# A change to a kernel

A Trainium2 kernel in raw Bass. Each change is traced through the code before it is run; then its result is given, and at the end why.

## The inputs

From the reference program:

~~~python
D_MODEL = 1024
BATCH = 1
SEQ = 256
DEPTH = 2
DEC_BATCH = 8
DEC_SEQ = 1
PAST_LEN = 2048
PAGE_SIZE = 128
HEAD_DIM = 64
MIX_WIDTH = D_MODEL
X_HEADS = 4
X_WIDTH = X_HEADS * HEAD_DIM
TOK_WIDTH = MIX_WIDTH - X_WIDTH
N_MEM = 256
M_HEADS = 8
M_HEAD_DIM = TOK_WIDTH // M_HEADS
CONV_W = 4
MLSTM_CHUNK = 64
N_Q = TOK_WIDTH // HEAD_DIM
N_KV = 4
GROUP = N_Q // N_KV
KV_WIDTH = N_KV * HEAD_DIM
CMP_STRIDE = 16
CMP_LEN = 2 * CMP_STRIDE
SLC_BLOCK = 64
N_SEL = 16
WINDOW = 512
Q_BLOCK = 128
D_FF = 2816
N_EXPERTS = 8
TOP_K = 2
E_FF = 7 * D_MODEL // 4
N_A = (DEPTH + 1) // 2
N_B = DEPTH // 2
A_IN = 4 * TOK_WIDTH + 2 * M_HEADS + X_WIDTH
B_IN = TOK_WIDTH + 6 * KV_WIDTH + 3 * N_Q + X_WIDTH
RMS_EPS = 1e-6
NEG = -1e30
BIG = 1e9
kernel_name = 'hybrid_mlstm_nsa_memory_decoder_step'
~~~

The reference program's inputs, by name, type and shape:

~~~text
x_prompt: float32 [1, 256, 1024]
x_sample: float32 [8, 1, 1024]
cache_mem_k: float32 [2, 8, 256, 4, 64]
cache_mem_v: float32 [2, 8, 256, 4, 64]
state_mlstm_C: float32 [1, 8, 8, 96, 96]
state_mlstm_n: float32 [1, 8, 8, 96]
state_mlstm_m: float32 [1, 8, 8]
state_mlstm_conv: float32 [1, 8, 3, 1536]
cache_nsa: float32 [1, 160, 128, 4, 4, 64]
cache_nsa_win: float32 [1, 8, 512, 2, 4, 64]
page_table: int32 [8, 16]
mem_prompt: float32 [1, 256, 1024]
norm_mix: float32 [2, 1024]
norm_mem: float32 [2, 1024]
norm_ffn: float32 [2, 1024]
norm_final: float32 [1024]
w_mem_kv: float32 [2, 1024, 512]
w_in_a: float32 [1, 1024, 3344]
b_gate_a: float32 [1, 16]
conv_a: float32 [1, 4, 1536]
head_norm_a: float32 [1, 768]
w_in_b: float32 [1, 1024, 2596]
b_gate_b: float32 [1, 36]
w_cmp1: float32 [1, 2, 2048, 64]
w_cmp2: float32 [1, 2, 64, 64]
pe_cmp: float32 [1, 2, 32, 64]
w_out: float32 [2, 1024, 1024]
w_ffn_gu: float32 [1, 1024, 5632]
w_ffn_d: float32 [1, 2816, 1024]
w_router: float32 [1, 1024, 8]
w_moe_gu: float32 [1, 8, 1024, 3584]
w_moe_d: float32 [1, 8, 1792, 1024]
~~~

## The kernel

This version passes the check below. Parts that the changes do not touch are left out, as marked.

~~~python
from contextlib import ExitStack
import numpy as np
import concourse.bass as bass
from concourse import mybir
F32 = mybir.dt.float32
F32R = mybir.dt.float32r
I32 = mybir.dt.int32
ALU = mybir.AluOpType
ACT = mybir.ActivationFunctionType
AX = mybir.AxisListType
P = 128
D = 1024
KT = D // P
TP, TS = 256, 8
NT = TP + TS
HD = 64
MH, MD = 8, 96
TOK = MH * MD
NQ, NKV, GRP = 12, 4, 3
# ... lines 20 to 32 left out
FAR = 1e30
SLOPES = [float(np.float32(2.0) ** np.float32(-8.0 * (h + 1) / NQ)) for h in range(NQ)]
RING = 3
SLOT = 4096
SHARED = {
# ... lines 38 to 40 left out
                ("kd_mm", 8), ("kn_mm", 2), ("ms_pt1", 1), ("om_mm", 6), ("pct", 1), ("ur_mm", 6), ("xr_mm", 3)),
    "once_mm": (("mkT_mm0", 1), ("gb_mm", 1), ("hn_mm", 1), ("hn_bc", 8), ("ms_o0", 1), ("mkT_mm1", 1), ("ms_o1", 1), ("qr_mm", 1),
                ("pc_s0", 1), ("pc_t", 1), ("pc_o", 1), ("im", 1), ("oc_mm", 1), ("cm_t", 1), ("cm_b", 1), ("cm_o", 1),
                ("rt", 1), ("cum", 1)),
    "proj_ev": (("woa_ev", 8), ("bq_ev", 6), ("bkv_ev", 9), ("wob_ev", 8)),
    "turn_ev": (("set_ev", 17), ("cvo_ev", 4), ("kd_ev", 8), ("kn_ev", 2), ("om_ev", 6), ("ur_lo", 6)),
    "once_dve": tuple((n, 1) for n in (
        "pre0", "mt_s", "bd0", "qk_done", "n_s", "bd", "hsq", "ms_q0", "ms_d0", "ms_p0", "ms_pte0", "mixm0", "u_split0",
        "bg_ev", "ms_q1", "ms_d1", "ms_p1", "ms_pte1", "mixm1", "qr_ev", "pc_d0", "pc_w", "pc_oe", "q12", "pc_d",
        "pc_p", "pc_s", "imp", "pct_ev", "sel", "oc_ev", "pz0", "cm_d", "cm_f", "cm_g", "mixT", "ur_0", "rank", "rt_d", "y_at",
        "m_ex", "f_acc0", "f_acc1", "f_rc0", "f_y0", "f_rc1", "f_y1", "f_acc2", "f_rc2", "f_y2")),
    "copied": (("qk_ev", 16), ("v_ev", 6), ("o_ev", 8)),
    "unit_mm": (("ff_mm", 30), ("m_pe", 288)),
    "parts": (("ff_sp", 30), ("m_sp", 288)),
    "hidden": (("ff_h", 22), ("m_h", 48)),
    "gated": (("ff_si", 22), ("m_si", 48)),
    "once_act": (("ms_e0", 1), ("gates", 3), ("ms_e1", 1), ("pc_e0", 1), ("pc_te", 1), ("pc_e", 1),
# ... lines 58 to 67 left out
GUC, GUJ, GUK = 448, 4, 2
DOWNK = (1, 2, 2, 2, 2, 2, 2, 1)
# ... lines 70 to 73 left out
TURNS = ((0, 4), (4, 3), (7, 4), (11, 3))
POOLED = ()
def low_count(e, c):
    pooled = sum(x <= c for x in POOLED)
    if c in POOLED:
# ... lines 79 to 86 stand in the diff
    def add(name, a):
        a = np.asarray(a, np.float32).reshape(P, -1)
        CONSTS[name] = (sum(c.shape[1] for c in cols), a.shape[1])
        cols.append(a)
    add("ident", np.eye(P))
# ... lines 92 to 101 left out
    for h in range(NQ):
        g[h, h // GRP] = 1
# ... lines 104 to 107 left out
    first = np.zeros((P, 1, 33, 33))
    first[:] = (np.arange(33)[None, :] < np.arange(33)[:, None])
    add("lower", first)
    add("count", np.broadcast_to(np.arange(P) + 1, (P, P)))
    add("first", np.broadcast_to(P * np.arange(NE), (P, NE)))
# ... lines 113 to 121 left out
def _cmp_prompt_arrays():
# ... lines 123 to 125 left out
    bias = -np.where(d >= 0, d, FAR) * np.array(SLOPES)[:, None]
    return np.ascontiguousarray(np.stack([bias, d >= 0], 1).reshape(P, -1).astype(np.float32))
# ... lines 128 to 132 left out
def bc(ap, axis, n):
    v = ap.unsqueeze(axis)
    shape = list(v.shape)
    shape[axis] = n
    return v.broadcast_to(tuple(shape))
def chunk_list(I):
# ... lines 139 to 151 left out
    for m in range(4):
        sl = slice(256 * m, 256 * m + 256)
# ... lines 154 to 178 left out
def build(nc, I, O):
    ctx = ExitStack()
    with ctx:
# ... lines 182 to 189 left out
        def S(name):
            name = STAGE.get(name, (name,))[0]
            if name not in sems:
                sems[name] = ctx.enter_context(nc.semaphore(name))
            return sems[name]
        def done(name, n=1):
            sem, before = STAGE.get(name, (name, 0))
            return S(sem), before + n
        bank = [ctx.enter_context(nc.psum_tensor(f"bank{i}", [P, 512], F32)) for i in range(8)]
# ... lines 199 to 226 left out
        small = sb("small", [P, 512])
# ... lines 228 to 383 left out
        q12 = area(P, TS, NKV, NQ)[HD:P]
        qblk = area(P, TS, 2, 32)
# ... lines 386 to 390 left out
        vcp = area(P, NKV, HD)
        kcp2 = area(P, NKV, 16)
# ... lines 393 to 396 left out
        gp = area(P, 2, 36)
        qT = area(P, 6, NT)
# ... lines 399 to 414 left out
        pT = area(P, 2, 4, P)
        cmpt = area(P, 2, 2, NQ, 16)
# ... lines 417 to 422 left out
        hs = area(P, 2, 512)
        hs, kc = hs[0:HD], hs[HD:P]
# ... lines 425 to 436 left out
        qrow = area(TS, TOK)
# ... lines 438 to 440 left out
        pcT3 = area(96, 8, P)
        assert place() <= v_place + TS * 256
        top[0] = pc_place
        scp = area(P, 2, NQ, 32)
# ... lines 445 to 452 left out
        oP = sq.rearrange("p k n -> p (k n)")[:, 0:2 * TOK].rearrange("p (i c) -> p i c", i=2)
# ... lines 454 to 491 left out
            def link(ins, name=None, signal=True):
                if not signal:
                    return
                s = name or own
                counts[s] = counts.get(s, 0) + 1
                ins.then_inc(S(s), 1)
                eng.wait_ge(*done(s, counts[s]))
# ... lines 499 to 565 left out
        def mem_attend(pe, mm, tr, L, between=None):
            pm, pmT, mks, mvs, mksT, xqz, pms, pmsT = MEMPLACES[L]
            o = 8 * L
            def scores(n):
# ... lines 570 to 574 left out
            def turn(n):
# ... lines 576 to 581 left out
            def values(n):
# ... lines 583 to 680 left out
        def mem_attend_act(act, link, f, L):
# ... lines 682 to 690 left out
            for b in range(TS):
# ... lines 692 to 694 left out
                link(f(mksT[:, b % 2, :], bank[b % 2][:, :], ACT.Copy), "ms_k")
            act.wait_ge(*done(f"ms_d{L}"))
            link(f(pms, pms, ACT.Exp), f"ms_e{L}")
        def layer_b_pe(pe, mm, tr, got, norm):
# ... lines 699 to 741 left out
            for n in range(8):
                br, g = n // 4, n % 4
                if n >= 2:
                    pe.wait_ge(*done("kd_ev", n - 1))
                for t in range(2):
                    m = tr(bank[n % 2][0:HD, P * t:P * t + P], kvP[:, t, 2 + 2 * br, HD * g:HD * g + HD], P)
                m.then_inc(S("kd_mm"), 1)
            pe.wait_ge(*done("bg_ev"))
# ... lines 750 to 752 left out
            for c in range(2):
                for i in range(CST):
                    m = mm(bank[4][0:HD, c:c + 1], w1[:, c, i % 8, i // 8, :], pec[:, c, i:i + 1], i == 0, i == CST - 1)
            m.then_inc(S("kn_mm"), 1)
            pe.wait_ge(*done("kn_ev", 2))
            mem_attend(pe, mm, tr, 1)
            pe.wait_ge(*done("mixm1"))
            for t in range(6):
# ... lines 761 to 794 stand in the diff
                i = n % 2
                pe.wait_ge(S("p_e"), n + 1)
                if n:
                    pe.wait_ge(S("p_te"), n)
                for br in range(2):
                    for t in range(i + 1):
                        m = tr(bank[6][:, TP * br + P * t:TP * br + P * t + P], sc[:, n % 3, br, P * t:P * t + P], P)
                m.then_inc(S("p_t"), 1)
            def values(n):
# ... lines 804 to 817 stand in the diff
                    turn_weights(PROMPT["turn"][s])
                if s in PROMPT["values"]:
                    values(PROMPT["values"][s])
            compress_pe(pe, mm, tr, prompt)
            compress_keys(pe, mm, TS)
            pe.wait_ge(S("p_oe"), 2 * NQ)
            compress_values(pe, mm, TS)
            for j in range(6):
                if j >= 2:
                    pe.wait_ge(*done("om_ev", j - 1))
                for i in range(2):
                    m = tr(bank[j % 2][:, P * i:P * i + P], oP[:, i, P * j:P * j + P], P)
                m.then_inc(S("om_mm"), 1)
                if j == 1:
                    compress_scores(pe, mm, TS)
            pe.wait_ge(*done("om_ev", 6))
            pe.wait_ge(*done("pc_p"))
            for i in range(2):
                m = mm(bank[i][0:NKV, 0:4 * NCMP], grp[0:NQ, :], pc[:, 4 * i:4 * i + 4, 0:NCMP])
# ... lines 837 to 847 left out
            def turn(n):
                b, c, j, keys = key_rows(n)
# ... lines 850 to 855 left out
                for r in range(4):
                    m = tr(bank[n % 2][:, P * r:P * r + P], keys[:, r, :], P)
                m.then_inc(S("kt_t"), 1)
            def scores_s(b):
                for j in range(2):
# ... lines 861 to 863 left out
                    for c in range(4):
                        m = mm(bank[2 + b % 2][32 * c:32 * c + 32, :], qblk[:, b, j, :],
# ... lines 866 to 870 left out
                for j in range(2):
                    for r in range(4):
                        m = mm(bank[4 + b % 2][32 * r:32 * r + 32, 0:P], qblk[:, b, j, :],
# ... lines 874 to 978 left out
            def turn_hidden(e, g):
                first, n = TURNS[g]
# ... lines 981 to 983 left out
                for t in range(n):
                    m = tr(bank[6 + g % 2][:, P * t:P * t + P], h_e[:, P * (first + t):P * (first + t) + P], P)
                m.then_inc(S("m_tr"), 1)
            def block_of(e, more):
                pe.wait_ge(S("m_ul"), e + 1)
                for c in range(4 * GUJ):
# ... lines 990 to 995 left out
                    high, low, halves = unit_high(c), unit_low(c), (slice(0, GUC), slice(GUC, 2 * GUC))
# ... lines 997 to 1015 left out
                for c in range(4 * GUJ, UNITS):
                    first, n = DOWN0[c - 4 * GUJ], DOWNK[c - 4 * GUJ]
                    for g in (2, 3):
                        if first <= TURNS[g][0] < first + n:
# ... lines 1020 to 1022 left out
                    for i in range(n):
                        k, halves = first + i, (slice(0, 512), slice(512, D))
# ... lines 1025 to 1040 left out
            for i in range(3):
                rows = P if i < 2 else TS
                for k in range(KT):
                    m = tr(bank[(0, 2, 6)[i] + k // 4][0:rows, P * (k % 4):P * (k % 4) + P], xT[:, k, P * i:P * i + rows], P)
                m.then_inc(S("xr_mm"), 1)
# ... lines 1046 to 1052 stand in the diff
            return t // 16 + 1, t // 8 % 2, t // 4 % 2
        def flat(t):
            return xts[(t // 4) % 3]
        def piece(t, o, r):
            q, j = t // 2 % 2, t % 2
            src = bank[t % 2][HD * o:HD * o + HD, :].rearrange("p (n i r) -> p r i n", i=8, r=2)[:, r, :, :]
            dst = flat(t)[HD * r:HD * r + HD, :].rearrange("p (i g n) -> p i g n", i=8, g=NKV)
            return dst[:, :, 2 * j + o, 32 * q:32 * q + 32], src
        def piece0(n, o, r):
            kd, j = n // 2, n % 2
            src = bank[n % 2][HD * o:HD * o + HD, 0:TP].rearrange("p (n i r) -> p r i n", i=8, r=2)[:, r, :, :]
            dst = xt0[HD * r:HD * r + HD, kd, :].rearrange("p (i g n) -> p i g n", i=8, g=NKV)
            return dst[:, :, 2 * j + o, :], src
        def pair(kd, i):
            return w1[:, kd, i, :, :].rearrange("p a e -> p (a e)")
        def compress_prompt_pe(pe, mm, tr):
            for n in range(4):
                kd, j = n // 2, n % 2
                if n >= 2:
                    for part in range(2):
                        pe.wait_ge(S(f"xe{part}"), n - 1)
# ... lines 1074 to 1079 stand in the diff
                for i in range(8):
                    m = mm(acc(0, kd)[:, 0:64], pair(kd, i), xt0[:, kd, 64 * i:64 * i + 64], i == 0, i == 7)
                m.then_inc(S("cm"), 1)
        def compress_pe(pe, mm, tr, beside):
            def turn(t):
                c, h, kd = phase(t)
# ... lines 1086 to 1090 left out
                for n in range(4):
                    a = 256 * kd + P * j
                    m = tr(bank[t % 2][:, P * n:P * n + P], gat[:, h, 4 * q + n, a:a + P], P)
                m.then_inc(S("ct"), 1)
            def mul(t):
                c, h, kd = phase(t)
# ... lines 1097 to 1110 stand in the diff
                    mul(t - LATE)
                c, n = t // 16, t % 16
                if c and n == 10:
                    compress_keys(pe, mm, c)
                if c and n == 13:
                    compress_values(pe, mm, c)
# ... lines 1117 to 1130 stand in the diff
        def compress_values(pe, mm, c):
            nv = segments(c) - 1
            pe.wait_ge(S("kce"), c + 1)
            for r in range(1 if c else GRP):
                for g in range(NKV):
                    m = mm(bank[7][32 * r:32 * r + nv, HD * g:HD * g + HD], hs[:, 1, nv * g:nv * g + nv], w2[:, 1, :])
            m.then_inc(S("vv2"), 1)
        def compress_scores(pe, mm, c):
            b = c - 1
            pe.wait_ge(S("kve"), c + 1)
            if c == 1:
                pe.wait_ge(*done("q12"))
            for g in range(NKV):
                m = mm(bank[7][0:NQ, 256:256 + NCMP], q12[:, b, g, :],
                       kc[:, c % 2, NCMP * g:NCMP * g + NCMP], g == 0, g == NKV - 1)
            m.then_inc(S("cs_mm"), 1)
        def compress_add(dve, link, V, c, kd):
            ns = segments(c)
            nv, W = ns - 1, NKV * ns
            dve.wait_ge(S("hb"), 2 * c + kd + 1)
            if c:
                dve.wait_ge(S("vv2"), c)
            o = hs[:, kd, 0:NKV * nv].rearrange("p (g n) -> p g n", g=NKV)
            link(V.tensor_tensor(o, acc(c, kd)[0:HD, 0:W].rearrange("p (g n) -> p g n", g=NKV)[:, :, 0:nv],
                                 hb[:, kd, 0:W].rearrange("p (g n) -> p g n", g=NKV)[:, :, 1:ns], ALU.add), "hs")
        def compress_prompt_dve(dve, link, V):
            for n in range(4):
# ... lines 1158 to 1172 stand in the diff
                if c and n == 12:
                    compress_keys_dve(dve, link, V, c)
                if c and n == 15:
                    compress_values_dve(dve, link, V, c)
# ... lines 1177 to 1184 stand in the diff
            dve.wait_ge(S("kv2"), c + 1)
            if c == 0:
                k4 = bank[7][0:HD, 0:NKV * nv].rearrange("p (g n) -> p g n", g=NKV)
                link(V.tensor_copy(kcp2[0:HD, :, 0:nv], k4))
                link(V.tensor_copy(kcp2[HD:P, :, 0:nv], k4), "kce")
            else:
                if c >= 3:
                    dve.wait_ge(S("cs_mm"), c - 2)
                link(V.tensor_copy(kc[:, c % 2, 0:NKV * nv], bank[7][0:HD, 0:NKV * nv]), "kce")
        def compress_values_dve(dve, link, V, c):
            nv = segments(c) - 1
            dve.wait_ge(S("vv2"), c + 1)
            if c == 0:
                for r in range(GRP):
                    a = slice(32 * r, 32 * r + nv)
                    link(V.tensor_copy(vcp[a, :, :].rearrange("p g d -> p (g d)"), bank[7][a, 0:256]), "kve", r == GRP - 1)
            else:
                link(V.tensor_copy(vcmp[0:nv, c - 1, :], bank[7][0:nv, 0:256]), "kve")
        def compress_scores_dve(dve, link, V, c):
            dve.wait_ge(S("cs_mm"), c)
            link(V.scalar_tensor_tensor(pc[:, c - 1, 0:NCMP], d12b[:, 0:NCMP], nsl[0:NQ, :],
                                        bank[7][0:NQ, 256:256 + NCMP], ALU.mult, ALU.add), "cse")
        def compress_second(act, link, f, c, kd):
            W = NKV * segments(c)
            act.wait_ge(S("cm"), 2 + 16 * (c - 1) + 12 + 4 * kd if c else kd + 1)
            if c:
                act.wait_ge(S("hs"), 2 * c)
            link(f(hb[:, kd, 0:W], acc(c, kd)[HD:P, 0:W], ACT.Copy), "hb")
        def compress_prompt_act(act, link, f):
            for n in range(4):
# ... lines 1215 to 1236 stand in the diff
            for kd in range(2):
                act.wait_ge(S("hs"), 2 * c + kd + 1)
                o = hs[:, kd, 0:NKV * nv]
                link(f(o, o, ACT.Gelu_apprx_tanh, bias=hconst[:, kd:kd + 1]), "ge" if kd else None)
        def layer_b_dve(dve, link, V, norm):
# ... lines 1242 to 1245 left out
            for t in range(6):
                dve.wait_ge(*done("bq_mm", t + 1))
                link(V.tensor_scalar(qT[:, t, :], bank[t % 2][:, 0:NT], HD ** -0.5, None, ALU.mult), "bq_ev")
            mem_turn_dve(dve, link, V, 1)
            for n in range(9):
# ... lines 1251 to 1253 left out
                src = bank[2 + i][0:(P if i < 2 else TS), :].rearrange("p (a d) -> p a d", a=2)
                link(V.tensor_copy(dst, src), "bkv_ev")
            dve.wait_ge(*done("bg_mm", 1))
            dve.wait_ge(S("ld_gbb"), 32)
            for i in range(2):
                link(V.tensor_tensor(gp[:, i, :], bank[2 + i][:, 0:36], gbp, ALU.add))
            link(V.tensor_tensor(g8, bank[2][0:TS, 64:100], gbp[0:TS, :], ALU.add))
            link(V.tensor_tensor(g12, bank[4][0:NQ, 0:3 * TS].rearrange("p (c b) -> p c b", c=3), bc(gb12, 2, TS), ALU.add), "bg_ev")
            dve.wait_ge(*done("bg_mm", 3))
            link(V.tensor_scalar(xq[:, 0, :], bank[5][:, 0:NT], HD ** -0.5, None, ALU.mult))
            link(V.tensor_scalar(xq[:, 1, :], bank[6][:, 0:NT], HD ** -0.5, None, ALU.mult))
            for n in range(8):
                dve.wait_ge(*done("kd_mm", n + 1))
                link(V.tensor_copy(kdup[0:HD, n // 4, n % 4, :], bank[n % 2][0:HD, 0:TP]), signal=False)
                link(V.tensor_copy(kdup[HD:P, n // 4, n % 4, :], bank[n % 2][0:HD, 0:TP]), "kd_ev")
            dve.wait_ge(*done("kn_mm", 1))
            link(V.tensor_copy(pec.rearrange("p a b -> p (a b)"), bank[3][:, 0:32]), "kn_ev")
            dve.wait_ge(*done("kn_mm", 2))
            link(V.tensor_copy(hconst, bank[4][0:HD, 0:2]), "kn_ev")
            mem_attend_dve(dve, link, V, 1)
# ... lines 1274 to 1313 stand in the diff
                link(V.tensor_copy(q12[:, :, g, h], src))
                link(V.tensor_copy(qblk[64 * (g % 2):64 * (g % 2) + 64, :, g // 2, h], src), "q12" if h == NQ - 1 else None)
            def score(n):
                h, i = n // 2, n % 2
                nk, b0 = P * (i + 1), 128 + 8 * (n % 4)
# ... lines 1319 to 1321 left out
                link(V.scalar_tensor_tensor(sc[:, n % 3, :, 0:nk], bc(dist[:, i, 0:nk], 1, 2), -SLOPES[h],
                                            bank[5][:, :].rearrange("p (a k) -> p a k", a=2)[:, :, 0:nk], ALU.mult, ALU.add), "ps")
                link(V.tensor_reduce(small[:, b0:b0 + 2], sc[:, n % 3, :, 0:nk], AX.X, ALU.max, negate=True), "p_mx")
            def weigh(n):
                h, i = n // 2, n % 2
                s2 = small[:, 128 + 8 * (n % 4) + 2:128 + 8 * (n % 4) + 4]
                dve.wait_ge(S("p_e"), n + 1)
                link(V.reciprocal(s2, s2))
                link(V.tensor_tensor(s2, s2, gp[:, i, NQ + h:36:NQ], ALU.mult))
            def out(n):
                h, i = n // 2, n % 2
                b0 = 128 + 8 * (n % 4)
# ... lines 1334 to 1344 stand in the diff
                    weigh(PROMPT["weigh"][s])
                if s in PROMPT["out"]:
                    out(PROMPT["out"][s])
            dve.wait_ge(S("ld_d12"), 32)
            compress_dve(dve, link, V, prompt)
            compress_keys_dve(dve, link, V, TS)
            compress_values_dve(dve, link, V, TS)
            for j in range(6):
                dve.wait_ge(*done("om_mm", j + 1))
                link(V.tensor_copy(mixT[:, j, 0:TP], bank[j % 2][:, 0:TP]), "om_ev")
                if j == 1:
                    compress_scores_dve(dve, link, V, TS)
            mx, p_ = small[0:NQ, 160:168], pc[:, :, 0:NCMP]
            link(V.tensor_reduce(mx, p_, AX.X, ALU.max))
            link(V.tensor_tensor(p_, p_, bc(mx, 2, NCMP), ALU.subtract), "pc_d")
            dve.wait_ge(*done("pc_e"))
            link(V.tensor_reduce(mx, p_, AX.X, ALU.add))
            link(V.reciprocal(mx, mx))
# ... lines 1363 to 1365 left out
            for i in range(2):
                link(V.tensor_copy(psum4[:, 4 * i:4 * i + 4, 0:NCMP],
                                   bank[i][0:NKV, 0:4 * NCMP].rearrange("p (b n) -> p b n", b=4)))
            link(V.memset(imp, 1e9))
            mid = imp[:, :, 1:31]
            link(V.tensor_reduce(mid, psum4[:, :, 3:123].rearrange("p b (j w) -> p b j w", w=4), AX.X, ALU.add))
# ... lines 1372 to 1380 left out
            link(V.tensor_reduce(sel32, rank, AX.X, ALU.add))
# ... lines 1382 to 1385 left out
            def softmax_s(b):
# ... lines 1387 to 1396 left out
                link(V.tensor_reduce(mneg4[:, 0, b:b + 1], s_[:, 0:512], AX.X, ALU.max, negate=True))
                link(V.tensor_reduce(mneg4[:, 1, b:b + 1], s_[:, 512:512 + P], AX.X, ALU.max, negate=True), "s_mx")
# ... lines 1399 to 1413 left out
            link(V.tensor_reduce(m8, mall.rearrange("p (r c h) -> p r h c", r=2, c=4), AX.X, ALU.min))
# ... lines 1415 to 1440 left out
            def low_part(c, e):
# ... lines 1442 to 1446 left out
                V.tensor_tensor(unit_low(c), unit_slot(c), unit_high(c), ALU.subtract).then_inc(S("m_sp"), 1)
# ... lines 1448 to 1493 left out
            link(V.tensor_tensor(sl1[:, 1, :, :], place_, bc(C("first"), 1, 3), ALU.add))
# ... lines 1495 to 1504 left out
            def low_u(n):
                dve.wait_ge(S("m_copies"), 2 * n)
                for q in range(2):
                    ins = V.tensor_tensor(ub[:, 1, 4 * q:4 * q + 4, :].rearrange("p k n -> p (k n)"), bank[q][:, :],
                                          ub[:, 0, 4 * q:4 * q + 4, :].rearrange("p k n -> p (k n)"), ALU.subtract)
                ins.then_inc(S("m_ul"), 1)
            def low_hidden(e, g):
                first, n = TURNS[g]
                dve.wait_ge(S("m_th"), e * GUJ + (g + 1))
                V.tensor_tensor(hT_e[:, 1, first:first + n, :].rearrange("p k n -> p (k n)"), bank[6 + g % 2][:, 0:P * n],
                                hT_e[:, 0, first:first + n, :].rearrange("p k n -> p (k n)"), ALU.subtract).then_inc(S("m_tl"), 1)
# ... lines 1516 to 1539 left out
            link(V.tensor_reduce(w2s, slot2, AX.X, ALU.add))
            link(V.tensor_tensor(ws1, w2s[:, 0, :], w2s[:, 1, :], ALU.add))
            link(V.reciprocal(ws1, ws1))
# ... lines 1543 to 1552 left out
            def scale_y(i):
# ... lines 1554 to 1557 left out
                link(V.reciprocal(r, r), f"f_rc{i}")
# ... lines 1559 to 1568 left out
        def layer_b_act(act, link, f, root):
            root(3, NT)
            act.wait_ge(*done("bg_ev"))
            link(f(gp, gp, ACT.Sigmoid), "gates")
            link(f(g12, g12, ACT.Sigmoid), "gates")
# ... lines 1574 to 1586 stand in the diff
                act.wait_ge(S("p_mx"), n + 1)
                for br in range(2):
                    s_ = sc[:, n % 3, br, 0:nk]
                    link(f(s_, s_, ACT.Exp, bias=small[:, b0 + br:b0 + 1 + br], accum_out=small[:, b0 + 2 + br:b0 + 3 + br]),
                         "p_e" if br else None)
            def turned(n):
                nk = P * (n % 2 + 1)
                act.wait_ge(S("p_t"), n + 1)
                if n >= 2:
                    act.wait_ge(S("p_o"), n - 1)
# ... lines 1597 to 1602 stand in the diff
                    turned(PROMPT["turned"][s])
            compress_act(act, link, f, prompt)
            compress_gelu(act, link, f, TS)
            act.wait_ge(*done("pc_d"))
            link(f(pc[:, :, 0:NCMP], pc[:, :, 0:NCMP], ACT.Exp), "pc_e")
            def weights(b):
                act.wait_ge(S("s_mx"), b + 1)
                for r, (a, z) in enumerate(((0, 512), (512, 512 + P))):
                    link(f(s4[:, b % 2, a:z], s4[:, b % 2, a:z], ACT.Exp, bias=mneg4[:, r, b:b + 1], accum_out=sum4[:, r, b:b + 1]),
                         "s_e" if r else None)
            for n in range(10 * TS):
                b, c, j, keys = key_rows(n)
                act.wait_ge(S("kt_t"), n + 1)
                link(f(keys, bank[n % 2][:, :].rearrange("p (r n) -> p r n", r=4), ACT.Copy), "kt_e")
# ... lines 1617 to 1620 left out
            link(f(ex8, ex8, ACT.Exp), "cm_e")
            def high_part(c, e):
# ... lines 1623 to 1625 left out
                f(unit_high(c), unit_slot(c), ACT.Copy).then_inc(S("m_hi"), 1)
# ... lines 1627 to 1631 left out
            for n in range(6):
                i, cols = n // 2, slice(512 * (n % 2), 512 * (n % 2) + 512)
                b_ = bank[(4, 5, 0, 1, 6, 7)[n]]
                act.wait_ge(*done("ur_mm", n + 1))
                link(f(urow[:, 0, i, cols] if i < 2 else urow2[0:TS, cols], b_[0:(P if i < 2 else TS), :], ACT.Copy), "ur_hi")
            act.wait_ge(*done("rt_d"))
            link(f(lg[:, :, 1, :], lg[:, :, 1, :], ACT.Exp), "rt_e")
            link(f(silu_e[:, 0, 0:1], rstd[:, 0:1], ACT.Copy), "m_y")
            def block_rows(n):
                act.wait_ge(S("m_rows"), 2 * n - 1)
                for q in range(2):
                    ins = f(u_blk[:, 512 * q:512 * q + 512], bank[q][:, :], ACT.Copy)
                ins.then_inc(S("m_copies"), 1)
            def high_u(n):
                act.wait_ge(S("m_rows"), 2 * n)
                for q in range(2):
                    ins = f(ub[:, 0, 4 * q:4 * q + 4, :].rearrange("p k n -> p (k n)"), bank[q][:, :], ACT.Copy)
                ins.then_inc(S("m_copies"), 1)
            def high_hidden(e, g):
                first, n = TURNS[g]
                act.wait_ge(S("m_tr"), e * GUJ + (g + 1))
                f(hT_e[:, 0, first:first + n, :].rearrange("p k n -> p (k n)"), bank[6 + g % 2][:, 0:P * n], ACT.Copy).then_inc(S("m_th"), 1)
# ... lines 1654 to 1696 left out
        def layer_b_pool(pool, load, store):
# ... lines 1698 to 1721 left out
            pool.wait_ge(*done("mixm1"))
# ... lines 1723 to 1736 left out
            def low_pooled(e):
                for c in POOLED:
                    pool.wait_ge(S("m_hi"), e * UNITS + c + 1)
                    nc.gpsimd.tensor_tensor(unit_low(c), unit_slot(c), unit_high(c), ALU.subtract).then_inc(S("m_sq"), 1)
# ... lines 1741 to 1770 left out
        def moe_load(sp):
            def load(c, e):
                s = c % USLOTS
                if c < 4 * GUJ:
                    half, u, part = c // 8, c // 4 % 2, c % 4
                    a = EFF * u + 2 * GUC * half
                    src = I["w_moe_gu"][0, e].rearrange("(k p) c -> p k c", p=P)[:, GUK * part:GUK * part + GUK, a:a + 2 * GUC]
                else:
                    first, n = DOWN0[c - 4 * GUJ], DOWNK[c - 4 * GUJ]
                    src = I["w_moe_d"][0, e].rearrange("(k p) c -> p k c", p=P)[:, first:first + n, :]
                sp.dma_start(unit_slot(c), src).then_inc(S(f"mw{s}"), 16)
# ... lines 1782 to 1817 left out
        def _(sp):
# ... lines 1819 to 1843 left out
            for b in range(TS):
                numbers = page_numbers(b)
                for half in range(2):
                    if b:
                        sp.wait_ge(S("ct"), 4 + 16 * (b - 1) + 8 * half + 8)
# ... lines 1849 to 1851 left out
            for half in range(2):
                sp.wait_ge(S("ct"), 4 + 16 * (TS - 1) + 8 * half + 8)
# ... lines 1854 to 1856 left out
            sp.wait_ge(S("p_oe"), 2 * NQ)
# ... lines 1858 to 1867 left out
            for c in range(4):
                sp.dma_start(sel4[32 * c:32 * c + NQ, :, :].rearrange("p b j -> p (b j)"),
                             bc(scr_sel[c], 1, GRP)).then_inc(S("ld_sel"), 16)
# ... lines 1871 to 1879 left out
        def _(pe):
# ... lines 1881 to 1884 left out
            def mm(out, lhsT, rhs, first=True, last=True, **kw_):
                return nc.tensor.matmul(out, lhsT, rhs, start=first, stop=last, **kw_)
            def tr(out, in_, n):
                return nc.tensor.transpose(out, in_, ident[0:n, 0:n])
# ... lines 1889 to 1990 left out
            def scores(h):
# ... lines 1992 to 2027 left out
            for n in range(2 * MH):
                h, half = n // 2, n % 2
                pe.wait_ge(S("kd"), h + 1)
# ... lines 2031 to 2090 left out
        def _(dve):
# ... lines 2092 to 2192 left out
            def weigh(h):
# ... lines 2194 to 2235 left out
                link(V.tensor_tensor(qdiag[:, h % 2, :, :], bc(qks[:, h, :], 1, TS), bc(d8, 2, MD), ALU.mult), "kd")
# ... lines 2237 to 2280 left out
            def piece(n):
                name = f"gu{n // 2}" if n < DFF // P else f"dn{n - DFF // P}"
                s_, loaded = ring_at.at[name]
                dve.wait_ge(S(f"w_in{s_}"), loaded)
                if n < DFF // P:
                    c0 = (n % 2) * P
                    split(V, link, "ff_sp", by_gu(name)[:, :, c0:c0 + P], whi[:, n % 2, 0:2 * KT, :],
                          by_gu(name, ring_r)[:, :, c0:c0 + P])
                else:
                    split(V, link, "ff_sp", by_dn(name), whi[:, n % 2, :, :], by_dn(name, ring_r))
# ... lines 2291 to 2310 left out
            def f(out, in_, fn, **kw_):
                return nc.scalar.activation(out, in_, fn, **kw_)
# ... lines 2313 to 2369 left out
        def _(pool):
            def load(name, dst, src, **kw_):
                pool.dma_start(dst, src, **kw_).then_inc(S(name), 16)
            stores, named = [0], {}
            def store(dst, src, name="stored"):
                pool.dma_start(dst, src).then_inc(S(name), 16)
# ... lines 2376 to 2423 left out
def kernel(**inputs):
# ... lines 2425 to 2431 left out
    for name, a in laid.items():
        a = np.ascontiguousarray(a)
        arrays[f"in_{name}"] = a
        I[name] = nc.dram_tensor(f"in_{name}", a.shape, mybir.dt.from_np(a.dtype), kind="ExternalInput").ap()
# ... lines 2436 to 2440 left out
~~~

## The check

Each version is built for the chip and then run in the instruction-level simulator with its race detector on. The run must end, and the outputs must be finite and agree with the reference within bounds. A version can fail by a data race, a semaphore race, a deadlock, NaN or inf, wrong values, a read of memory that it has not written, or a refusal by the build. The simulator fills memory that was never written with NaN and refuses most reads of bytes that still belong to an earlier tile.

## Change 1, to the kernel above

~~~diff
--- before.py
+++ after.py
@@ -79,8 +79,10 @@
         return "m_sq", e * len(POOLED) + pooled
     return "m_sp", e * (UNITS - len(POOLED)) + (c + 1 - pooled)
 assert UNITS % USLOTS == 0 and UNITS % UHIGH == 0 and GUJ * GUC == EFF and 4 * GUK == KT
-PROMPT = {stage: {5 * n + first: n for n in range(2 * NQ)} for stage, first in (
-    ("scores", 2), ("score", 4), ("expo", 6), ("turn", 7), ("weigh", 8), ("turned", 9), ("values", 10), ("out", 12))}
+PROMPT = {stage: {28 + 4 * n + first: n for n in range(2 * NQ)} for stage, first in (
+    ("scores", 1), ("score", 3), ("expo", 5), ("turn", 6), ("weigh", 7), ("turned", 8), ("values", 9), ("out", 11))}
+BRANCH = {"mul": 2, "second": 4, "add": 5, "gelu": 6, "keys": 8, "keys_ev": 9, "values": 11, "values_ev": 12, "scores": 14,
+          "less": 16, "expo": 18, "weigh": 20, "turn": 22, "turned": 24, "out": 26, "out_ev": 28}
 CONSTS = {}
 def _const_arrays():
     cols = []
@@ -761,34 +763,42 @@
                 m = tr(bank[6 + t // 4][0:TS, P * (t % 4):P * (t % 4) + P], qT[:, t, TP:NT], P)
             m.then_inc(S("qr_mm"), 1)
             compress_prompt_pe(pe, mm, tr)
-            pe.wait_ge(*done("qr_ev"))
-            compress_keys(pe, mm, 0)
-            compress_values(pe, mm, 0)
-            pe.wait_ge(*done("kd_ev", 8))
-            pe.wait_ge(S("kve"), 1)
-            for i in range(2):
-                for h in range(NQ):
-                    r, a = slice(64 * (h % 2), 64 * (h % 2) + 64), 16 * (NQ * i + h)
-                    m = mm(bank[5 + h % 2][:, a:a + 15], qT[r, h // 2, P * i:P * i + P], kcp2[r, h // GRP, 0:15])
-            m.then_inc(S("pc_s0"), 1)
-            pe.wait_ge(*done("pc_w"))
-            for a in range(8):
-                m = tr(bank[6 + a // 4][0:96, P * (a % 4):P * (a % 4) + P], scp[:, a // 4, GRP * (a % 4):GRP * (a % 4) + GRP, :], P)
-            m.then_inc(S("pc_t"), 1)
-            pe.wait_ge(*done("pc_te"))
-            for r in range(GRP):
-                for a in range(8):
-                    m = mm(bank[5 + r][:, HD * a:HD * a + HD], pcT3[32 * r:32 * r + 15, a, :], vcp[32 * r:32 * r + 15, a % 4, :])
-            m.then_inc(S("pc_o"), 1)
-            pe.wait_ge(*done("pc_oe"))
+            def branch(s):
+                if s == BRANCH["mul"]:
+                    multiply_prompt(pe, mm)
+                if s == BRANCH["keys"]:
+                    pe.wait_ge(*done("qr_ev"))
+                    compress_keys(pe, mm, 0)
+                if s == BRANCH["values"]:
+                    compress_values(pe, mm, 0)
+                if s == BRANCH["scores"]:
+                    pe.wait_ge(*done("kd_ev", 8))
+                    pe.wait_ge(S("kve"), 1)
+                    for i in range(2):
+                        for h in range(NQ):
+                            r, a = slice(64 * (h % 2), 64 * (h % 2) + 64), 16 * (NQ * i + h)
+                            m = mm(bank[5 + h % 2][:, a:a + 15], qT[r, h // 2, P * i:P * i + P], kcp2[r, h // GRP, 0:15])
+                    m.then_inc(S("pc_s0"), 1)
+                if s == BRANCH["turn"]:
+                    pe.wait_ge(*done("pc_w"))
+                    for a in range(8):
+                        m = tr(bank[(4, 6)[a // 4]][0:96, P * (a % 4):P * (a % 4) + P],
+                               scp[:, a // 4, GRP * (a % 4):GRP * (a % 4) + GRP, :], P)
+                    m.then_inc(S("pc_t"), 1)
+                if s == BRANCH["out"]:
+                    pe.wait_ge(*done("pc_te"))
+                    for r in range(GRP):
+                        for a in range(8):
+                            m = mm(bank[4 + r][:, HD * a:HD * a + HD], pcT3[32 * r:32 * r + 15, a, :], vcp[32 * r:32 * r + 15, a % 4, :])
+                    m.then_inc(S("pc_o"), 1)
             def scores(n):
                 h, i = n // 2, n % 2
                 g, nk, r = h // GRP, P * (i + 1), slice(64 * (h % 2), 64 * (h % 2) + 64)
                 q = qT[r, h // 2, P * i:P * i + P]
                 if n:
                     pe.wait_ge(S("ps"), n)
-                if n >= 2:
-                    pe.wait_ge(S("p_oe"), n - 1)
+                else:
+                    pe.wait_ge(*done("pc_oe"))
                 mm(bank[5][:, 0:nk], q, kdup[r, 0, g, 0:nk])
                 mm(bank[5][:, TP:TP + nk], q, kdup[r, 1, g, 0:nk]).then_inc(S("p_s"), 1)
             def turn_weights(n):
@@ -804,14 +814,15 @@
                 h, i = n // 2, n % 2
                 g = h // GRP
                 pe.wait_ge(S("p_te"), n + 1)
-                if n + 1 < 2 * NQ:
-                    pe.wait_ge(S("ps"), n + 2)
+                if n:
+                    pe.wait_ge(S("p_oe"), n)
                 for br in range(2):
                     for t in range(i + 1):
-                        m = mm(bank[5][:, HD * br:HD * br + HD], pT[:, n % 2, 2 * br + t, :],
+                        m = mm(bank[4][:, HD * br:HD * br + HD], pT[:, n % 2, 2 * br + t, :],
                                kvP[:, t, 3 + 2 * br, HD * g:HD * g + HD], t == 0, t == i)
                 m.then_inc(S("p_o"), 1)
             def prompt(s):
+                branch(s)
                 if s in PROMPT["scores"]:
                     scores(PROMPT["scores"][s])
                 if s in PROMPT["turn"]:
@@ -1046,7 +1057,7 @@
         def segments(c):
             return TP // CST if c == 0 else NSEG
         def acc(c, kd):
-            return bank[2 + (2 * c + kd) % 3]
+            return bank[2 + kd]
         STEPS = 16 * TS
         LATE = 5
         def phase(t):
@@ -1074,6 +1085,7 @@
                 for i in range(2):
                     m = tr(bank[n % 2][:, P * i:P * i + P], kvP[:, i, kd, P * j:P * j + P], P)
                 m.then_inc(S("ct"), 1)
+        def multiply_prompt(pe, mm):
             for kd in range(2):
                 for part in range(2):
                     pe.wait_ge(S(f"xe{part}"), 2 * kd + 2)
@@ -1097,14 +1109,14 @@
                 if t % 4 == 0:
                     for part in range(2):
                         pe.wait_ge(S(f"xe{part}"), 4 + t + 4)
-                    if h == 0 and 2 * c + kd >= 3:
-                        pe.wait_ge(S("hs"), 2 * c + kd - 2)
+                    if h == 0:
+                        pe.wait_ge(S("hs"), 2 * (c - 1) + kd + 1)
                 out = acc(c, kd)[:, :].rearrange("p (g n) -> p g n", g=NKV)[:, :, 64 * h:64 * h + 64]
                 for i in (2 * (t % 4), 2 * (t % 4) + 1):
                     m = mm(out, pair(kd, i), flat(t)[:, 256 * i:256 * i + 256], i == 0, i == 7)
                 m.then_inc(S("cm"), 1)
             turn(0)
-            for t in range(STEPS):
+            for t in range(STEPS + LATE):
                 if t + 1 < STEPS:
                     turn(t + 1)
                 if t >= LATE:
@@ -1117,14 +1129,9 @@
                 if c >= 2 and n == 0:
                     compress_scores(pe, mm, c - 1)
                 beside(t)
-            for t in range(STEPS - LATE, STEPS):
-                mul(t)
-            compress_scores(pe, mm, TS - 1)
         def compress_keys(pe, mm, c):
             nv = segments(c) - 1
             pe.wait_ge(S("ge"), c + 1)
-            if c == 1:
-                pe.wait_ge(*done("pc_oe"))
             if c >= 2:
                 pe.wait_ge(S("cse"), c - 1)
             mm(bank[7][0:HD, 0:NKV * nv], w2[:, 0, :], hs[:, 0, 0:NKV * nv]).then_inc(S("kv2"), 1)
@@ -1158,15 +1165,14 @@
                 dve.wait_ge(S("ct"), n + 1)
                 for r in range(2):
                     link(V.tensor_copy(*piece0(n, 1, r)), "xe1", r == 1)
-            compress_add(dve, link, V, 0, 0)
-            compress_add(dve, link, V, 0, 1)
         def compress_dve(dve, link, V, beside):
-            for t in range(STEPS):
-                dve.wait_ge(S("ct"), 4 + t + 1)
-                if t % 4 == 0:
-                    dve.wait_ge(S("cm"), 2 + max(0, t - 8))
-                for r in range(2):
-                    link(V.tensor_copy(*piece(t, 1, r)), "xe1", r == 1)
+            for t in range(STEPS + LATE):
+                if t < STEPS:
+                    dve.wait_ge(S("ct"), 4 + t + 1)
+                    if t >= 8 and t % 4 == 0:
+                        dve.wait_ge(S("cm"), 2 + t - 8)
+                    for r in range(2):
+                        link(V.tensor_copy(*piece(t, 1, r)), "xe1", r == 1)
                 c, n = t // 16, t % 16
                 if c and n in (2, 6):
                     compress_add(dve, link, V, c, n // 4)
@@ -1177,8 +1183,6 @@
                 if c >= 2 and n == 2:
                     compress_scores_dve(dve, link, V, c - 1)
                 beside(t)
-            compress_scores_dve(dve, link, V, TS - 1)
-            compress_add(dve, link, V, TS, 0)
             compress_add(dve, link, V, TS, 1)
         def compress_keys_dve(dve, link, V, c):
             nv = segments(c) - 1
@@ -1215,22 +1219,20 @@
                 act.wait_ge(S("ct"), n + 1)
                 for r in range(2):
                     link(f(*piece0(n, 0, r), ACT.Copy), "xe0", r == 1)
-            compress_second(act, link, f, 0, 0)
-            compress_second(act, link, f, 0, 1)
         def compress_act(act, link, f, beside):
-            for t in range(STEPS):
-                act.wait_ge(S("ct"), 4 + t + 1)
-                if t % 4 == 0:
-                    act.wait_ge(S("cm"), 2 + max(0, t - 8))
-                for r in range(2):
-                    link(f(*piece(t, 0, r), ACT.Copy), "xe0", r == 1)
+            for t in range(STEPS + LATE):
+                if t < STEPS:
+                    act.wait_ge(S("ct"), 4 + t + 1)
+                    if t >= 8 and t % 4 == 0:
+                        act.wait_ge(S("cm"), 2 + t - 8)
+                    for r in range(2):
+                        link(f(*piece(t, 0, r), ACT.Copy), "xe0", r == 1)
                 c, n = t // 16, t % 16
                 if c and n in (1, 5):
                     compress_second(act, link, f, c, n // 4)
                 if c and n == 8:
                     compress_gelu(act, link, f, c)
                 beside(t)
-            compress_second(act, link, f, TS, 0)
             compress_second(act, link, f, TS, 1)
         def compress_gelu(act, link, f, c):
             nv = (TP // CST if c == 0 else NSEG) - 1
@@ -1274,40 +1276,50 @@
             dve.wait_ge(*done("qr_mm"))
             link(V.tensor_copy(qrow[:, 0:512], bank[6][0:TS, :]))
             link(V.tensor_copy(qrow[:, 512:TOK], bank[7][0:TS, 0:TOK - 512]), "qr_ev")
-            q4 = qrow.rearrange("p (g r d) -> p g r d", g=NKV, r=GRP)
-            for br in range(2):
+            link(V.memset(scp, 0.0))
+            compress_prompt_dve(dve, link, V)
+            link(V.memset(q12, 0.0))
+            link(V.memset(qblk, 0.0))
+            def new_scores(br):
+                q4 = qrow.rearrange("p (g r d) -> p g r d", g=NKV, r=GRP)
                 link(V.tensor_tensor(qprod.rearrange("p (g r d) -> p g r d", g=NKV, r=GRP), q4,
                                      bc(kvS[:, 2 + 2 * br, :].rearrange("p (g d) -> p g d", g=NKV), 2, GRP), ALU.mult))
                 link(V.tensor_reduce(new_s[:, br, :], qprod.rearrange("p (h d) -> p h d", h=NQ), AX.X, ALU.add, negate=True))
-            link(V.memset(scp, 0.0))
-            link(V.memset(q12, 0.0))
-            link(V.memset(qblk, 0.0))
-            compress_prompt_dve(dve, link, V)
-            compress_keys_dve(dve, link, V, 0)
-            compress_values_dve(dve, link, V, 0)
-            dve.wait_ge(*done("gates", 3))
-            dve.wait_ge(S("ld_cmpt"), 16)
-            dve.wait_ge(*done("pc_s0"))
             w = scp[:, :, :, 0:15]
-            bias, seen = cmpt[:, 0, :, :, 0:15], cmpt[:, 1, :, :, 0:15]
             mp, lp = (small[:, a:a + 24].rearrange("p (i h) -> p i h", i=2) for a in (192, 216))
-            for o in range(2):
-                src = bank[5 + o][:, 0:384].rearrange("p (i h n) -> p i h n", i=2, h=NQ)
-                link(V.tensor_tensor(w[:, :, o:NQ:2, :], src[:, :, o:NQ:2, 0:15], bias[:, :, o:NQ:2, :], ALU.add))
-            link(V.tensor_reduce(mp, w, AX.X, ALU.max))
-            link(V.tensor_tensor(w, w, bc(mp, 3, 15), ALU.subtract), "pc_d0")
-            dve.wait_ge(*done("pc_e0"))
-            link(V.tensor_tensor(w, w, seen, ALU.mult))
-            link(V.tensor_reduce(lp, w, AX.X, ALU.add))
-            link(V.tensor_scalar(lp, lp, 1e-30, None, ALU.max))
-            link(V.reciprocal(lp, lp))
-            link(V.tensor_tensor(lp, lp, gp[:, :, 0:NQ], ALU.mult))
-            link(V.tensor_tensor(w, w, bc(lp, 3, 15), ALU.mult), "pc_w")
-            o5 = oP.rearrange("p i (g r d) -> p i g r d", g=NKV, r=GRP)
-            dve.wait_ge(*done("pc_o"))
-            for r in range(GRP):
-                link(V.tensor_copy(o5[:, :, :, r, :], bank[5 + r][:, :].rearrange("p (i g d) -> p i g d", i=2, g=NKV)),
-                     "pc_oe" if r == GRP - 1 else None)
+            def branch(s):
+                if s == BRANCH["add"]:
+                    compress_add(dve, link, V, 0, 0)
+                    compress_add(dve, link, V, 0, 1)
+                if s in (BRANCH["gelu"], BRANCH["gelu"] + 1):
+                    new_scores(s - BRANCH["gelu"])
+                if s == BRANCH["keys_ev"]:
+                    compress_keys_dve(dve, link, V, 0)
+                if s == BRANCH["values_ev"]:
+                    compress_values_dve(dve, link, V, 0)
+                if s == BRANCH["less"]:
+                    dve.wait_ge(S("ld_cmpt"), 16)
+                    dve.wait_ge(*done("pc_s0"))
+                    for o in range(2):
+                        src = bank[5 + o][:, 0:384].rearrange("p (i h n) -> p i h n", i=2, h=NQ)
+                        link(V.tensor_tensor(w[:, :, o:NQ:2, :], src[:, :, o:NQ:2, 0:15], cmpt[:, 0, :, o:NQ:2, 0:15], ALU.add))
+                    link(V.tensor_reduce(mp, w, AX.X, ALU.max))
+                    link(V.tensor_tensor(w, w, bc(mp, 3, 15), ALU.subtract), "pc_d0")
+                if s == BRANCH["weigh"]:
+                    dve.wait_ge(*done("gates", 3))
+                    dve.wait_ge(*done("pc_e0"))
+                    link(V.tensor_tensor(w, w, cmpt[:, 1, :, :, 0:15], ALU.mult))
+                    link(V.tensor_reduce(lp, w, AX.X, ALU.add))
+                    link(V.tensor_scalar(lp, lp, 1e-30, None, ALU.max))
+                    link(V.reciprocal(lp, lp))
+                    link(V.tensor_tensor(lp, lp, gp[:, :, 0:NQ], ALU.mult))
+                    link(V.tensor_tensor(w, w, bc(lp, 3, 15), ALU.mult), "pc_w")
+                if s == BRANCH["out_ev"]:
+                    o5 = oP.rearrange("p i (g r d) -> p i g r d", g=NKV, r=GRP)
+                    dve.wait_ge(*done("pc_o"))
+                    for r in range(GRP):
+                        link(V.tensor_copy(o5[:, :, :, r, :], bank[4 + r][:, :].rearrange("p (i g d) -> p i g d", i=2, g=NKV)),
+                             "pc_oe" if r == GRP - 1 else None)
             def spread_queries(h):
                 g = h // GRP
                 src = qT[64 * (h % 2):64 * (h % 2) + 64, h // 2, TP:NT]
@@ -1334,11 +1346,12 @@
                 o = oP[:, i, HD * h:HD * h + HD]
                 dve.wait_ge(S("p_o"), n + 1)
                 for br in range(2):
-                    link(V.scalar_tensor_tensor(o, bank[5][:, HD * br:HD * br + HD], small[:, b0 + 2 + br:b0 + 3 + br], o,
+                    link(V.scalar_tensor_tensor(o, bank[4][:, HD * br:HD * br + HD], small[:, b0 + 2 + br:b0 + 3 + br], o,
                                                 ALU.mult, ALU.add), "p_oe" if br else None)
             def prompt(s):
-                if s < NQ:
-                    spread_queries(s)
+                branch(s)
+                if 8 <= s < 8 + NQ:
+                    spread_queries(s - 8)
                 if s in PROMPT["score"]:
                     score(PROMPT["score"][s])
                 if s in PROMPT["weigh"]:
@@ -1574,13 +1587,20 @@
             link(f(g8, g8, ACT.Sigmoid), "gates")
             mem_attend_act(act, link, f, 1)
             compress_prompt_act(act, link, f)
-            compress_gelu(act, link, f, 0)
-            act.wait_ge(*done("pc_d0"))
-            link(f(scp[:, :, :, 0:15], scp[:, :, :, 0:15], ACT.Exp), "pc_e0")
-            act.wait_ge(*done("pc_t"))
-            for i in range(2):
-                link(f(pcT3[:, 4 * i:4 * i + 4, :].rearrange("p a q -> p (a q)"), bank[6 + i][0:96, :], ACT.Copy),
-                     "pc_te" if i else None)
+            def branch(s):
+                if s == BRANCH["second"]:
+                    compress_second(act, link, f, 0, 0)
+                    compress_second(act, link, f, 0, 1)
+                if s == BRANCH["gelu"]:
+                    compress_gelu(act, link, f, 0)
+                if s == BRANCH["expo"]:
+                    act.wait_ge(*done("pc_d0"))
+                    link(f(scp[:, :, :, 0:15], scp[:, :, :, 0:15], ACT.Exp), "pc_e0")
+                if s == BRANCH["turned"]:
+                    act.wait_ge(*done("pc_t"))
+                    for i in range(2):
+                        link(f(pcT3[:, 4 * i:4 * i + 4, :].rearrange("p a q -> p (a q)"), bank[(4, 6)[i]][0:96, :], ACT.Copy),
+                             "pc_te" if i else None)
             def expo(n):
                 i = n % 2
                 nk, b0 = P * (i + 1), 128 + 8 * (n % 4)
@@ -1597,6 +1617,7 @@
                 link(f(pT[:, n % 2, :, :].rearrange("p (a t) n -> p a (t n)", a=2)[:, :, 0:nk],
                        bank[6][:, :].rearrange("p (a k) -> p a k", a=2)[:, :, 0:nk], ACT.Copy), "p_te")
             def prompt(s):
+                branch(s)
                 if s in PROMPT["expo"]:
                     expo(PROMPT["expo"][s])
                 if s in PROMPT["turned"]:
~~~

### Trace

1. The diff, in order.
- `PROMPT`: stage steps become 28+4n+first. New `BRANCH` step table.
- PE: the chunk-0 branch becomes `branch(s)`; `pc_t` uses banks 4 and 6, `pc_o` banks 4, 5, 6; `scores(0)` waits `pc_oe`.
- PE `values`: output in bank 4, waits `p_oe` n, drops `ps` n+2.
- `acc`: bank 2+kd. `multiply_prompt` is split off.
- `compress_pe`: the `hs` wait changes, the loop grows to STEPS+LATE = 133, and the tail goes; in `compress_keys` the `c == 1` `pc_oe` wait goes.
- DVE and ACT compress loops: 133 trips, `cm` wait only for t >= 8, the prompt's add and second move into `branch`, and some tail calls go.
- DVE: `new_scores`, memsets and branch stages; `out` reads bank 4; `spread_queries` moves to steps 8..19.
- ACT: gelu, expo and turned become branch stages.

2. Does every PROMPT stage fit in 133 trips? The last n is 23: 28+92+11 = 131 for `out`, `values` 129, `turned` 128. All are below 133. `beside(t)` is called on every trip on all three engines. BRANCH ends at 28, before `scores(0)` at 29.

3. Tail work in the 133-trip loops, STEPS=128, c = t//16. For t=128..132, c=8 and n=0..4.
- PE: `mul(t-LATE)` covers 123..127. `c >= 2 and n == 0` at t=128 gives `compress_scores(7)`, replacing the removed `compress_scores(TS-1)`.
- DVE: n=2 gives `compress_add(8,0)` and `compress_scores_dve(7)`. n=6 is never reached, so the tail keeps `compress_add(TS,1)`.
- ACT: n=1 gives `compress_second(8,0)`; the tail keeps `compress_second(TS,1)`.
Each tail item occurs once.

4. `cm` counts. `multiply_prompt` increments twice. In the printed `compress_prompt_pe` each kd did `cm` +1, so after it cm=2, and mul(t) makes 3+t. At t=8 the copiers wait cm 2, meaning only `multiply_prompt` finished. `flat(t)` is `xts[(t//4)%3]`: trips 8..11 use xts[2], trips 12..15 use xts[0], which waits cm 6, i.e. mul(0..3). The old code waited cm 2 for t=0, 4 and 8; now t=0 and t=4 wait for nothing. Could an `xts` buffer alias `xt0`? `xt0` is read by `multiply_prompt` at step 2. The old wait of 2 at t=0 merely came free, because the prompt muls were earlier. The new wait at t=8 for cm 2 has a purpose only if xts[2] shares bytes with `xt0`. The placement of `xts` and `xt0` is left out. At t=2 and t=3 the copies run unordered with `multiply_prompt`, so an alias with xts[0] would race; the printed lines do not show one.

5. Does the t=8 wait deadlock? PE reaches `multiply_prompt` at `beside(2)`, after turn(3). turn(2) may wait for `xe` of turn 0 (t%2 banks), which DVE and ACT supply without `cm`. At step 2 it waits xe parts 2·kd+2 ≤ 4, all from the prompt copies. It passes. Had the t=0 wait remained, turn(2) before step 2 would have blocked; its removal is what permits this.

6. Prompt chain.
- ACT `second` at step 4: `act.wait_ge(S("cm"), kd+1)`, set at PE step 2. DVE at step 5 waits hb 1 and 2, then writes hs. ACT `gelu` at step 6 waits hs 1 and 2.
- PE `keys` at step 8 waits ge 1. DVE `keys_ev` at step 9; PE `values` at step 11 waits kce 1; DVE at step 12.
- PE `scores` at step 14 waits kve 1. DVE `less` 16, ACT `expo` 18, DVE `weigh` 20, PE `turn` 22, ACT `turned` 24, PE `out` 26, DVE `out_ev` 28.
- PE at step s has already issued turn(s+1), which needs the `xe` pieces of s-1. DVE at piece s waits ct 4+s+1, issued by PE in trip s-1. So a PE stage at s may depend on DVE step s-1 or earlier, and DVE at s may depend on PE step s-1 or earlier. Every pair is at least one apart.

7. Collision with c=1 work, trips 16..31, and acc banks 2 and 3.
- mul(0) at t=5, kd=0, waits hs ≥ 2·0+0+1 = 1, from DVE step 5. At PE t=5, DVE step 5 needs hb from ACT step 4, which needs cm from PE step 2. PE's turn(6) precedes mul(0) and needs xe of piece 4. DVE step 5 waits ct 4+6, i.e. turn(5), issued in trip 4. It is free.
- kd=1 at phase(8): `t // 8 % 2` is 1 for t=8..15, with the middle value of `phase` being t//8%2 and the last t//4%2. `c, h, kd = phase(t)`, so h = t//8%2 and kd = t//4%2. mul(4), kd=1, h=0, waits hs 2, also from step 5.
- mul(0) writes bank 2 after hs 1. Reads of acc(0,0) by ACT precede `hb` 1, and DVE reads precede `hs` 1. Ordered.
- For c=2, mul(16) waits hs 3, from `compress_add(1,0)` at DVE t=18. PE runs mul(16) at t=21. `compress_second(1,0)` waits cm 2+12 = 14, i.e. mul(11): the h=1, kd=0 quarter is t=8..11, available at PE t=16, while ACT needs it at t=17. `second(1,1)` waits cm 18, mul(15), PE t=20; ACT t=21. mul(20) waits hs 4 from DVE t=22, at PE t=25. Good.

8. Is the hs buffer still in use? `compress_add(1,0)` at DVE t=18 waits `vv2` 1, from PE step 11; it rewrites hs after keys 0 and values 0 were read. hb is rewritten by ACT at t=17 after hs 2. `compress_gelu(1)` at ACT t=24 waits hs 4.

9. Bank 7. Keys at c=1 run at PE t=26; the removed wait was `pc_oe`. Old `pc_o` used banks 5, 6, 7, so the wait guarded bank 7. New `pc_o` uses 4, 5, 6, and `pc_t` 4 and 6. So bank 7 holds keys/values 0, `qrow` and the c≥1 work. Keys 0 waits `qr_ev`. Values 0 waits kce 1. Keys 1 writes bank 7 columns 0..255 or so; it waits ge 2 and follows `vv2` 1, whose reader is `kve` 1, awaited at PE step 14. That closes it. Values 1 at t=29 waits kce 2. `compress_scores(1)` at t=32 waits kve 2 and `q12`.

10. `q12` is signalled at DVE step 8+11 = 19, long before. `vv2` c=1: `compress_values_dve(1)` at t=31.

11. Banks 5, 6 and 4 in the branch. `pc_s0` writes banks 5 and 6 at PE step 14. Bank 6 was last read at `qr_ev`, awaited at step 8. Bank 5's last user is the memory attention, with `mixm1` awaited. `pc_t` writes bank 4 and 6 at step 22 after `pc_w`, which follows DVE's reads of 5 and 6. Bank 4's last users are `hconst` (`kn_ev` 2, awaited by PE) and the memory attention, with `mixm1` awaited. Formerly acc(0,1)=bank 3 and acc(1,0)=bank 4, so bank 4 is now free. `pc_o` waits `pc_te`, which covers the reads of 4 and 6.

12. Prompt loop. `scores(n)` at 29+4n waits `ps` n; for n=0 `pc_oe`, set at DVE 28. `score` 31, `expo` 33, `turn` 34, `weigh` 35, `turned` 36, `values` 37, `out` 39. scores(n) no longer waits `p_oe`, since bank 5 holds only scores; the DVE reader of bank 5 is `ps`. `values(n)` waits `p_oe` n: out(n-1) is at 35+4n, values(n) at 37+4n. Order holds, and bank 4's first use follows `pc_oe`. turn(n) into bank 6 at 34+4n waits `p_te` n from `turned(n-1)` at 32+4n. pT double-buffers with `p_o` n-1.

13. sc slots n%3: score(n) writes slot n%3 at DVE 31+4n, previously read by turn(n-3) on PE at 22+4n. Lines 1319 to 1321 are left out; they hold the waits. The last possible requirement, `p_t` n-2, is met at 22+4n. `small` slots n%4: out(n-4) precedes score(n) on DVE.

14. `pcT3` and `scp` placement: `top[0] = pc_place` precedes `scp`, and the assertion ends `pcT3` inside `v_place + TS*256`. `qrow` lies in the same run of areas as `pcT3`. The old order finished `qrow`'s reads (new_s products) before anything later. Now `new_scores` reads `qrow` at DVE steps 6 and 7, `pcT3` is written at ACT step 24, after `pc_t`, `pc_w` and DVE step 20. Ordered even under an alias.
`qprod`, though, is written at steps 6 and 7, after the memsets of `scp`, `q12`, `qblk` and after `compress_prompt_dve`. If `qprod` shares bytes with `scp`, `q12` or `hs`, later use would be damaged. Formerly `qprod` finished before the scp memset. The place of `qprod` is in left-out lines, as is that of `xts`. Likewise `qrow` must survive the copies into `xt0` and xts pieces 0..7.

15. `qrow` and `pcT3` share a region named by `v_place`, of TS*256 words. The names after `qrow` in lines 438 to 440 probably include `qprod`. `v_place` looks like the store of `vcmp`, or of something of width 256 per row: `vcmp[0:nv, c-1, :]` is 256 wide for TS rows. So `qrow`, `qprod` and `pcT3` would lie over `vcmp`. `vcmp` is first written at c=1, `compress_values_dve(1)`, DVE t=31. `pcT3` is read by PE `pc_o`, step 26, and DVE waited `pc_o` at 28. Ordered. This placement keeps `qprod` away from `scp`, which starts at `pc_place`, the home of `pc`. `pc` is first written by `compress_scores_dve(1)` at DVE t=34; `scp` was last read by `pc_t` at PE step 22. Ordered through `pc_o`.

16. `gates` is now awaited at DVE 20; ACT issued it before `mem_attend_act`. ACT's exp into `scp` at 18 and DVE's `w` product at 20 are ordered by `pc_e0`. Partition-shifted copies and operands are as printed before. `hb` against `hs` keeps the same form. `oP` aliases `sq`, first written at DVE 28, before `out(0)` at 39.

17. DVE `kce`, `kc` parity: `kc[:, 1]` for c=1 at DVE t=28; c≥3 waits cs_mm c-2. `compress_keys(2)` waits `cse` 1 at PE t=42, set at DVE t=34. After the loop `compress_keys(TS)` waits ge 8 and `cse` 7; `compress_scores_dve(7)` ran at DVE t=130. On DVE at t=130, `compress_add(8,0)` waits hb 17 from ACT t=129, cm 2+112+12 = 126, mul(123), PE t=128. It closes.

18. Weighing. Counts, banks and the step lattice all close; the removed waits have replacements or lost their cause. The riskiest new access is the unguarded pieces 2 and 3 into `xts` beside `multiply_prompt` reading `xt0`, along with the late `qprod` writes. The retained wait at t=8 matches a layout where only the third `xts` slot overlaps `xt0`, but the lines that settle it are left out. For the banks, the closing line is `pe.wait_ge(*done("pc_oe"))` in `scores(0)`. The forecast is a pass, with a data race over the unprinted placement as the main residue.

Verdict before the run: it passes the check (chance of passing: 73 in 100).

### Result

The version deadlocked.

~~~text
DeadlockException: Deadlock detected!
simulate(): machine quiescent with 15 timeline(s) still parked — deadlock:
  Core 0: DVE waits for an instruction of its own.
  The program has branches, so an instruction said to be still to come may never run.
  Core 0: DVE is stuck at I-11813 (EventSemaphore, just before kernel.py:1175): once_dve (Sem118) is 22 and must be >= 24. DVE I-11829 (TensorTensor, kernel.py:1316) would add 1, but comes 9 instructions after this wait, on the same engine; 27 more instructions would add to it.
  Core 0: PL is stuck at I-15556 (EventSemaphore, just before kernel.py:2393): once_dve (Sem118) is 22 and must be >= 31. DVE I-11829 (TensorTensor, kernel.py:1316) would add 1, but comes 9 instructions after I-11813, where DVE is stuck; 27 more instructions would add to it.
  Core 0: SP is stuck at I-15771 (FusedRegOps, just before kernel.py:1871): ct (Sem113) is 
~~~

## Trying a fix

DVE's line says `once_dve` is 22 and must reach 24, and the next increment lies nine instructions further on the same engine. `done` turns a name's position in the `once_dve` tuple into its count: `pc_d0` 21, `pc_w` 22, `pc_oe` 23, `q12` 24. `link` waits for that count after each increment, so code order must match. The change moves `spread_queries` to steps 8 to 19, placing `q12` after `pc_d0` (step 16) but before `pc_w` (20) and `pc_oe` (28). Its increment makes 22; its own wait asks 24. PL's 31 is `oc_ev`, a consequence; SP's line is cut. The tuple must list `q12` second. Moving the spreading beyond step 28 would end at 40, too late for `compress_scores(1)` at trip 32. The printed `once_mm` and `once_act` orders still match.

~~~diff
--- before.py
+++ after.py
@@ -47,5 +47,5 @@
     "once_dve": tuple((n, 1) for n in (
         "pre0", "mt_s", "bd0", "qk_done", "n_s", "bd", "hsq", "ms_q0", "ms_d0", "ms_p0", "ms_pte0", "mixm0", "u_split0",
-        "bg_ev", "ms_q1", "ms_d1", "ms_p1", "ms_pte1", "mixm1", "qr_ev", "pc_d0", "pc_w", "pc_oe", "q12", "pc_d",
+        "bg_ev", "ms_q1", "ms_d1", "ms_p1", "ms_pte1", "mixm1", "qr_ev", "pc_d0", "q12", "pc_w", "pc_oe", "pc_d",
         "pc_p", "pc_s", "imp", "pct_ev", "sel", "oc_ev", "pz0", "cm_d", "cm_f", "cm_g", "mixT", "ur_0", "rank", "rt_d", "y_at",
         "m_ex", "f_acc0", "f_acc1", "f_rc0", "f_y0", "f_rc1", "f_y1", "f_acc2", "f_rc2", "f_y2")),
~~~

The counts become `q12` 22, `pc_w` 23 and `pc_oe` 24, which is the order of DVE steps 19, 20 and 28. Every wait through `done` moves with them, the names from `pc_d` on keep their counts, and the total is unchanged. The new stages after step 19 now run for the first time, so a race over unprinted placements of `qprod`, `xts` or `xt0` could still show. The printed dependencies close, so a pass is more likely. Chance of passing: 82 in 100.

The patched version passed the check.

The run confirms the reordering: the patched version passed, though it was not run on a chip. The patch cures the fault by making the three thresholds follow issue order, and gives up no overlap and no part of the change. "The tuple must list `q12` second" holds only among the four names quoted: in the whole tuple `q12` is entry 22, directly after `pc_d0`. The forecast race over unprinted placements did not show.

## Why change 1 failed

The table sets the order because `done` returns `before + n` and `link` makes the engine wait for that value after its own increment. Names that share a semaphore must therefore be signalled in table order. In the kernel before the change, the whole branch, with "pc_w" and "pc_oe", ran before the loop in which `spread_queries` signals "q12", and that kept the order. A chip would hang as well, since the engine waits on an increment queued behind its own wait (not run).

The trace in hindsight. Step 10 went wrong: "`q12` is signalled at DVE step 8+11 = 19, long before." It computed the right step but did not set it against the shared table and the self-wait in `link`. Setting step 19 beside weigh 20 and out_ev 28, both used in step 6, would have shown the order broken.

Step 6's lattice compared only producers and consumers on different engines, so it could not see a DVE wait on later DVE work. Step 11's "after `pc_w`" and step 14's "after `pc_t`, `pc_w` and DVE step 20" rest on PE's wait for `pc_w`, whose count in the failing version, 22, the increment of "q12" could meet before `pc_w` was signalled. There only the order of turns and pieces in step 6, whose waits are in left-out lines, would hold PE back. In the patched version that wait asks for 23.

Step 18's claim that all counts close is therefore false. The `cm`, `hs` and `hb` numbers in steps 4, 7 and 17 recount correctly. Step 17's "waits ge 8" does not: `pe.wait_ge(S("ge"), c + 1)` with c = TS = 8 asks for 9, a slip that has no part in this failure. Nor has step 9's "columns 0..255 or so", which is false: `mul` fills four groups of 128 columns, so the keys of chunks from 1 on write 4 · 127 = 508 columns of bank 7. Step 7's "kd=1 at phase(8)" is wrong as well, since `phase(8)` gives kd = 0; the same step goes on with the right reading. The `xts` and `qprod` overlap named as the main residue is not what failed, and the patched version keeps those accesses and passes.

To carry over. When a change moves stages that share one cumulative semaphore, list the shared table beside the new issue order on the signalling engine and recompute each threshold, including the engine's wait on its own increment.
